# Two hybrid layers: attention, gated linear attention, retention and gated feed-forward

A Trainium2 kernel in Tile, and a series of changes to it. Each change is traced through the code, then its result is given.

The kernel runs two layers over 512 positions and 1024 features, with activations held in 128-partition tiles of the 65-slot `slots` pool. Weights stream as numbered units from `wall` through six `wr` buffers. ScalarE copies each into a high part in `wh`, VectorE subtracts to give a low part in `wl`, and TensorE forms each weight product with three matmuls. `unit()` hands out units strictly by count, so `_plan` and `_layout` must agree with the order in which `layer` asks for them; in each layer, two groups of 14 units each form a seven-product block scheme in `pair_group`. Generators in `queue` and closures in `pend` are emitted between matmuls by `tick` and `flush`, and Tile derives the semaphores from the order in which the code emits the accesses.

## The inputs

The reference program's inputs, by name, type and shape:

~~~text
x: float32 [1, 512, 1024]
c: float32 [1, 1024]
norm1_g: float32 [2, 1024]
norm2_g: float32 [2, 1024]
w_ada: float32 [2, 1024, 6144]
b_ada: float32 [2, 6144]
w_in: float32 [2, 1024, 5140]
w_gla_a2: float32 [2, 16, 256]
b_gla_a: float32 [2, 256]
b_fox_f: float32 [2, 4]
ret_norm_g: float32 [2, 512]
gla_norm_g: float32 [2, 128]
q_norm_g: float32 [2, 128]
k_norm_g: float32 [2, 128]
w_br: float32 [2, 3, 512, 1024]
w_mg: float32 [2, 1024, 3072]
b_mg: float32 [2, 3072]
w_o: float32 [2, 1024, 1024]
w_up: float32 [2, 1024, 5632]
w_conv: float32 [2, 3, 2816]
b_conv: float32 [2, 2816]
w_down: float32 [2, 2816, 1024]
~~~

## The kernel

This version passes the check below. Parts that the changes do not touch are left out, as marked.

~~~python
from contextlib import ExitStack
import concourse.bass as bass
import concourse.tile as tile
from concourse import mybir
from concourse._compat import with_exitstack
F32 = mybir.dt.float32
F32R = mybir.dt.float32r
BF16 = mybir.dt.bfloat16
AF = mybir.ActivationFunctionType
ALU = mybir.AluOpType
AX = mybir.AxisListType
E_ = ("e", 0)
P0 = ("p", 0)
P1 = ("p", 1)
P2 = ("p", 2)
L = 2
W0, W1, W2 = 10, 5, 10
K0, K1 = 2, 5
GB0 = 8
S0, S1, S2, S3 = 5, 2, 10, 8
NA = 3
D = 1024
S = 512
NH = 4
HD = 128
DFF = 2816
KD = D // 128
KFF = DFF // 128
NB = S // 128
EPS = 1e-6
GKW = 276
UW = 1024
PC = {}
# ... lines 34 to 38 left out
NP = _o
CC = {}
# ... lines 41 to 45 left out
NC = _o
H0 = slice(0, S // 2)
H1 = slice(S // 2, S)
def _plan():
    v, w = [], [0]
    def plain(n):
        for _ in range(n):
            v.append(("r", w[0]))
            w[0] += 1
    def pair():
        b = w[0]
        a11, a21, a22, a12 = ((b + 2 * i, b + 2 * i + 1) for i in range(4))
        for i in range(2):
            v.append(("r", a11[i]))
        for i in range(2):
            v.append(("s", a21[i], a21[i], a22[i], ALU.add))
        for i in range(2):
            v.append(("s", a11[i], a21[i], a11[i], ALU.subtract))
        for i in range(2):
            v.append(("r", a12[i]))
        for i in range(2):
            v.append(("s", a12[i], a12[i], a11[i], ALU.subtract))
        for i in range(2):
            v.append(("s", a11[i], a22[i], a11[i], ALU.subtract))
        for i in range(2):
            v.append(("r", a22[i]))
        w[0] += 8
    for _ in range(L):
        plain(8 + 3 + 2)
        pair()
        pair()
        plain(12 + 36 + 8 + 6 + 2 * (KFF - 3) + KFF)
    lim, m = [0], 0
    for t in v:
        m = max([m] + [i + 1 for i in t[1:4] if isinstance(i, int)])
        lim.append(m)
    return v, lim
@with_exitstack
def tile_hybrid_layers(ctx: ExitStack, tc: tile.TileContext, xT, cvec, wall, wada, par, a2, cst, tabs, out):
    nc = tc.nc
    PS = bass.MemoryType.PSUM
    const = ctx.enter_context(tc.tile_pool(name="const", bufs=1))
    slots = ctx.enter_context(tc.tile_pool(name="slots", bufs=NSLOT))
    wr_p = ctx.enter_context(tc.tile_pool(name="wr", bufs=6))
    wh_p = ctx.enter_context(tc.tile_pool(name="wh", bufs=5))
    wl_p = ctx.enter_context(tc.tile_pool(name="wl", bufs=5))
    sm_p = ctx.enter_context(tc.tile_pool(name="sm", bufs=2))
    dr_p = ctx.enter_context(tc.tile_pool(name="dr", bufs=2, space=bass.MemoryType.DRAM))
    psm = ctx.enter_context(tc.tile_pool(name="psm", bufs=8 - NA, space=PS))
    psa = ctx.enter_context(tc.tile_pool(name="psa", bufs=NA, space=PS))
    V, A, G, T, Q = nc.vector, nc.scalar, nc.gpsimd, nc.tensor, nc.sync
    def slot(nm, dt=F32):
        return slots.tile([128, S], dt, tag="slot", name=nm)
    def bm(nm="bm"):
        return psm.tile([128, S], F32, tag="m", name=nm)
    live = [0]
    def free(n=1):
        live[0] -= n
    def ba(nm="ba"):
        live[0] += 1
        return psa.tile([128, S], F32, tag="a", name=nm)
    C = const.tile([128, NC], F32, tag="cst", name="cst")
    def cc(n):
        o, w = CC[n]
        return C[:, o:o + w]
    P_l = [const.tile([128, NP], F32, tag=f"par{l}", name=f"par{l}") for l in range(L)]
    def pp(l, n, i=0, w=1):
        o, _ = PC[n]
        return P_l[l][:, o + i:o + i + w]
    mod = [const.tile([128, 48], F32, tag=f"mod{l}", name=f"mod{l}") for l in range(L)]
    der = [const.tile([128, 32], F32, tag=f"der{l}", name=f"der{l}") for l in range(L)]
    a2t = [const.tile([21, 256], F32, tag=f"a2{l}", name=f"a2{l}") for l in range(L)]
    cact = const.tile([128, D], F32, tag="cact", name="cact")
    ones = const.tile([128, 128], F32, tag="ones", name="ones")
    onesr = const.tile([128, 128], F32R, tag="onesr", name="onesr")
    warm = const.tile([128, S], BF16, tag="warm", name="warm")
    x = [slot("x") for _ in range(KD)]
    state = {"prep": 0, "lo": 0, "dma": 0}
    raw, wgt = {}, {}
    plan, wlim = _plan()
    NU = len(plan)
    def dma_to(u):
        while state["dma"] < wlim[min(u, NU)]:
            i = state["dma"]
            raw[i] = wr_p.tile([128, UW], F32, tag="wr", name="wr")
            Q.dma_start(out=raw[i], in_=wall[i])
            state["dma"] += 1
    def prep_hi(u):
        while state["prep"] < min(u, NU):
            i = state["prep"]
            dma_to(i + 1)
            p = plan[i]
            if p[0] == "s":
                prep_lo(i - 1)
                V.tensor_tensor(raw[p[1]], raw[p[2]], raw[p[3]], op=p[4])
            hi = wh_p.tile([128, UW], F32R, tag="wh", name="wh")
            A.copy(hi, raw[p[1]])
            wgt[i] = (hi, None)
            state["prep"] += 1
    def prep_lo(u):
        while state["lo"] < min(u, NU):
            i = state["lo"]
            hi = wgt[i][0]
            lo = wl_p.tile([128, UW], F32R, tag="wl", name="wl")
            V.tensor_tensor(lo, raw[plan[i][1]], hi.bitcast(F32), op=ALU.subtract)
            wgt[i] = (hi, lo)
            state["lo"] += 1
    def prep_to(u):
        prep_hi(u)
        prep_lo(u)
# ... lines 156 to 158 left out
    def ada_dma():
        if ada_jobs and not ada_raw:
            l, b, post = ada_jobs.pop(0)
            r = wr_p.tile([128, D], F32, tag="wr", name="ar")
            Q.dma_start(out=r, in_=wada[l * 48 + b])
            ada_raw.append((l, b, post, r))
    def ada_sum(l, b, r):
        V.scalar_tensor_tensor(out=r, in0=r, scalar=1.0, in1=cact, op0=ALU.mult, op1=ALU.mult,
                               accum_out=mod[l][:, b:b + 1])
    def ada_step():
        if ada_raw:
            l, b, post, r = ada_raw.pop(0)
            ada_sum(l, b, r)
            if post:
                post()
        ada_dma()
    def ada_need(l, sec):
        while any(j[:2] <= (l, sec * 8 + 7) for j in ada_raw + ada_jobs):
            ada_step()
    def ada_fin(l, sec, k0, k1):
        m = mod[l][:, sec * 8 + k0:sec * 8 + k1]
        b = pp(l, "bada", sec * 8 + k0, k1 - k0)
        if sec in (1, 4):
            V.scalar_tensor_tensor(out=m, in0=m, scalar=1.0, in1=b, op0=ALU.add, op1=ALU.add)
            V.tensor_tensor(m, m, pp(l, "g1" if sec == 1 else "g2", k0, k1 - k0), op=ALU.mult)
        else:
            V.tensor_tensor(m, m, b, op=ALU.add)
    for l in range(L):
        for sec in ((0, 1, 2, 3, 4, 5) if l else (2, 3, 4, 5)):
            for b in range(8):
                ada_jobs.append((l, sec * 8 + b, (lambda l=l, sec=sec: ada_fin(l, sec, 0, 8)) if b == 7 else None))
    def setup_layer(l):
        Q.dma_start(out=P_l[l], in_=par[l])
        Q.dma_start(out=a2t[l], in_=a2[l])
    def derive(l):
        d = der[l]
        V.tensor_scalar(d[:, 0:24], pp(l, "bmg", 0, 24), 0.5, None, op0=ALU.mult)
        V.tensor_scalar(d[:, 24:28], pp(l, "retg", 0, 4), 0.5, None, op0=ALU.mult)
        V.tensor_scalar(d[:, 28:29], pp(l, "glag"), 0.5, None, op0=ALU.mult)
        V.tensor_scalar(d[:, 29:30], pp(l, "qg"), float(HD) ** -0.5, None, op0=ALU.mult)
    pend = []
    active = []
    queue = []
    def flush():
        while pend:
            pend.pop(0)()
    def advance(kind):
        for g in list(active):
            t = g[1]
            if g[2] or t[0] != kind:
                continue
            if kind == "p" and live[0] + t[1] > NA:
                return
            if len(t) > 2 and not all(t[2]()):
                return
            g[2] = True
            g[1] = next(g[0], None)
            if g[1] is None:
                active.remove(g)
    def tick(n=1, fl=True):
        for g in active:
            g[2] = False
        if cool[0] > 0:
            cool[0] -= 1
        if queue and len(active) < 8 and cool[0] == 0:
            it, cool[0] = queue.pop(0)
            active.append([it, next(it), False])
        advance("e")
        if fl:
            flush()
        advance("p")
        if ada_on[0] and tickcount[0] % 2 == 1:
            ada_step()
        tickcount[0] += 1
    tickcount = [0]
    cool = [0]
    ada_on = [True]
    def drain():
        flush()
        while active or queue:
            tick(1)
    def mm3(o, wh, wl, ah, al, first, last):
        T.matmul(o, lhsT=wh, rhs=ah, start=first, stop=False)
        T.matmul(o, lhsT=wh, rhs=al, start=False, stop=False)
        T.matmul(o, lhsT=wl, rhs=ah, start=False, stop=last)
    cur = [0]
    depth = [3]
    far = [1]
    def ahead():
        prep_to(cur[0] + depth[0])
        dma_to(cur[0] + depth[0] + far[0])
    def unit():
        u = cur[0]
        prep_to(u + 1)
        cur[0] += 1
        return wgt.pop(u)
    def col_block(act, evac, half=True, ticks=1):
        ahead()
        wh, wl = unit()
        o = bm()
        for kc in range(KD):
            sl = slice(kc * 128, kc * 128 + 128)
            mm3(o, wh[:, sl], wl[:, sl], act[kc][0], act[kc][1], kc == 0, kc == KD - 1)
            if kc == 3:
                tick(ticks)
        pend.append(lambda: evac(o))
        tick(ticks, False)
    HS = (slice(0, S // 2), slice(S // 2, S))
    FULL = slice(0, S)
    def square_acc(k, acc, ts=FULL):
        if k == 0:
            A.activation(acc[:, ts], x[k][:, ts], AF.Square)
        else:
            t = slot("sq")
            A.activation(t[:, ts], x[k][:, ts], AF.Square)
            V.tensor_tensor(acc[:, ts], acc[:, ts], t[:, ts], op=ALU.add)
    class Norm:
        def __init__(self, acc):
            self.acc = acc
            self.ps = bm("nrm")
            self.pb = bm("nrmb")
            self.rb = slot("rb")
            self.v = sm_p.tile([128, 4], F32, tag="v", name="v")
            self.r = sm_p.tile([128, 4], F32, tag="r", name="r")
        def sums(self, b0, b1):
            for b in range(b0, b1):
                T.matmul(self.ps[:, b:b + 1], lhsT=self.acc[:, b * 128:b * 128 + 128], rhs=ones[:, 0:1],
                         start=True, stop=True)
            v, r = self.v[:, b0:b1], self.r[:, b0:b1]
            V.tensor_scalar(v, self.ps[:, b0:b1], 1.0 / D, EPS, op0=ALU.mult, op1=ALU.add)
            G.tensor_tensor(r, v, cc("mhalf").to_broadcast([128, b1 - b0]), op=ALU.pow)
        def spread(self, b0, b1, copy=True):
            for b in range(b0, b1):
                T.matmul(self.pb[:, b * 128:b * 128 + 128], lhsT=self.r[:, b:b + 1].to_broadcast([128, 128]),
                         rhs=cc("ident"), start=True, stop=True)
            if copy:
                self.copy(b0, b1)
        def copy(self, b0, b1):
            ts = slice(b0 * 128, b1 * 128)
            A.copy(self.rb[:, ts], self.pb[:, ts])
    def h_alloc():
        return [(slot("hhi", F32R), slot("hlo", F32R)) for _ in range(KD)]
# ... lines 301 to 313 left out
    def h_b(l, sec, k, t, h, ts):
        Bcol = mod[l][:, sec * 8 + k:sec * 8 + k + 1]
        V.scalar_tensor_tensor(out=h[k][1][:, ts], in0=t[:, ts], scalar=Bcol, in1=h[k][0][:, ts].bitcast(F32),
                               op0=ALU.add, op1=ALU.subtract)
    def ada0_load(k):
        for i in (1, 0):
            for q in range(2):
                ada0[k, i, q] = slot("ad")
                Q.dma_start(out=ada0[k, i, q], in_=wada[i * 8 + k, :, q * S:q * S + S])
    def ada0_part(kc, i):
        part = sm_p.tile([128, 2], F32, tag="part", bufs=4, name="part")
        for q in range(2):
            r = ada0[kc, i, q]
            V.scalar_tensor_tensor(out=r, in0=r, scalar=1.0, in1=cact[:, q * S:q * S + S], op0=ALU.mult,
                                   op1=ALU.mult, accum_out=part[:, q:q + 1])
        return part
    def ada0_fin(kc, i, part, E):
        m = mod[0][:, i * 8 + kc:i * 8 + kc + 1]
        E.tensor_tensor(m, part[:, 0:1], part[:, 1:2], op=ALU.add)
        E.tensor_tensor(m, m, pp(0, "bada", i * 8 + kc), op=ALU.add)
        if i:
            E.tensor_scalar(m, m, 1.0, None, op0=ALU.add)
            E.tensor_tensor(m, m, pp(0, "g1", kc), op=ALU.mult)
    def ada0_sum(kc, i, E=G):
        ada0_fin(kc, i, ada0_part(kc, i), E)
    def head_group(l, sec, nm, h, half):
        live[0] += NA
        GB = GB0 if not half else 6
        depth[0] = 1
        banks = [psa.tile([128, S], F32, tag="a", name="ga") for _ in range(NA)] + [bm() for _ in range(GB - NA)]
# ... lines 344 to 384 left out
            def hc(n=1):
                for _ in range(n):
                    if hq:
                        kc, hf = hq.pop(0)
                        hp.append((kc, hf, h_a(l, sec, kc, nm.rb, h, HS[hf])))
                    if hp and (len(hp) > 1 or not hq):
                        kc, hf, t = hp.pop(0)
                        h_b(l, sec, kc, t, h, HS[hf])
# ... lines 393 to 412 left out
    def tail_blocks(js, n, wof, act, upd, sq, acc, nxt):
# ... lines 414 to 421 left out
                    def f(hf=hf, j=j, kc=kc):
                        wh, wl = wof(j, kc)
                        mm3(os[j, hf][:, HS[hf]], wh, wl, act[kc][0][:, HS[hf]], act[kc][1][:, HS[hf]], kc == 0, kc == n - 1)
                        if kc == n - 1:
                            upd(j, os[j, hf], HS[hf])
                            sq(j, acc, HS[hf])
# ... lines 428 to 432 left out
        for i, f in enumerate(t):
# ... lines 434 to 439 left out
            if i == S1:
                prep_to(cur[0] + 1)
                dma_to(cur[0] + 4)
            if i == S3:
                prep_to(cur[0] + 2)
        return nm
    def split(src, nm, scale=None):
        hi = slot(nm + "h", F32R)
        lo = slot(nm + "l", F32R)
        if scale is None:
            A.copy(hi, src)
            V.tensor_tensor(lo, src, hi.bitcast(F32), op=ALU.subtract)
        else:
            A.activation(hi, src, AF.Copy, scale=scale)
            V.scalar_tensor_tensor(out=lo, in0=src, scalar=scale, in1=hi.bitcast(F32), op0=ALU.mult, op1=ALU.subtract)
        return hi, lo
    def layer(l, nm, h):
        R = {}
        def qk_norm(i):
            raw_t = R["qk", i]
            sq = slot("qsq")
            yield E_
            A.activation(sq, raw_t, AF.Square)
            yield E_
            sh, sl = split(sq, "qs")
            yield P1
            ps = ba("qn")
            T.matmul(ps, lhsT=onesr, rhs=sh, start=True, stop=False)
            T.matmul(ps, lhsT=onesr, rhs=sl, start=False, stop=True)
            yield E_
            y, t, v = slot("qy"), sq, slot("qv")
            A.activation(y, ps, AF.Ln, bias=cc("eps"), scale=1.0 / HD)
# ... lines 472 to 474 left out
            G.tensor_tensor(t, t, v, op=ALU.mult)
            yield E_
            free()
            V.scalar_tensor_tensor(out=y, in0=t, scalar=1.5, in1=y, op0=ALU.add, op1=ALU.mult)
            g = der[l][:, 29:30] if i < 4 else pp(l, "kg")
            V.scalar_tensor_tensor(out=raw_t, in0=raw_t, scalar=g, in1=y, op0=ALU.mult, op1=ALU.mult)
            R["qn", i] = True
        banks = head_group(l, 0, nm, h, l > 0)
        ada_on[0] = False
        if l == 0:
            setup_layer(1)
            derive(1)
        def qk_evac(i):
            def f(o):
                R["qk", i] = slot("qk")
                if i % 2:
                    A.copy(R["qk", i], o)
                else:
                    V.tensor_copy(R["qk", i], o)
                queue.append((qk_norm(i), 2))
            return f
        A.preload_act_table_set("natural_log_exp_and_others")
        for i, o in enumerate(banks):
            qk_evac(i)(o)
        ahead()
        free(NA)
        tabd = sm_p.tile([128, 4], F32, tag="tabd", name="tabd")
        V.tensor_tensor(tabd, mod[l][:, 4:8], mod[l][:, 0:4], op=ALU.subtract)
        tt = {}
        def t_item(k):
            yield E_
            ta, tb = slot("ta"), slot("tb")
            c, d = tks.pop((l, k)), tks.pop((l, k + 4))
            bd = mod[l][:, k + 4:k + 5]
            V.tensor_tensor(ta[:, H0], c[:, H1], c[:, H0], op=ALU.subtract)
            V.scalar_tensor_tensor(out=ta[:, H1], in0=d[:, H1], scalar=bd, in1=ta[:, H0], op0=ALU.add,
                                   op1=ALU.subtract)
            V.scalar_tensor_tensor(out=tb[:, H0], in0=d[:, H1], scalar=tabd[:, k:k + 1], in1=c[:, H1], op0=ALU.add,
                                   op1=ALU.subtract)
            V.scalar_tensor_tensor(out=tb[:, H1], in0=d[:, H0], scalar=bd, in1=ta[:, H1], op0=ALU.add,
                                   op1=ALU.subtract)
            yield E_
            ah, bh = slot("tah", F32R), slot("tbh", F32R)
            A.copy(ah, ta)
            A.copy(bh, tb)
            yield E_
            al, bl = slot("tal", F32R), slot("tbl", F32R)
            V.tensor_tensor(al, ta, ah.bitcast(F32), op=ALU.subtract)
            V.tensor_tensor(bl, tb, bh.bitcast(F32), op=ALU.subtract)
            tt[k, 1], tt[k, 2] = (ah, al, 0), (ah, al, 256)
            tt[k, 3], tt[k, 4] = (bh, bl, 0), (bh, bl, 256)
        def pair_group(done):
            flush()
            while live[0] > NA - 1:
                tick()
            q = {}
            for k in range(4):
                q[k, 11], q[k, 12] = (*h[k], 0), (*h[k], 256)
                q[k, 21], q[k, 22] = (*h[k + 4], 0), (*h[k + 4], 256)
            bA, bB = [bm(), bm()], [bm(), bm()]
            o11, o12, o21, o22 = ([slot("pr"), slot("pr")] for _ in range(4))
            def prod(banks, key, first, evac):
                ahead()
                us = [unit()]
                ahead()
                us.append(unit())
                for t in range(2):
                    for k in range(4):
                        ah, al, o = q[k, key] if key > 4 else tt[k, key]
                        ts = slice(o + t * 128, o + t * 128 + 128)
                        wh, wl = us[k // 2]
                        ws = slice((k % 2) * S, (k % 2) * S + S)
                        T.matmul(banks[t], lhsT=ah[:, ts], rhs=wh[:, ws], start=first and k == 0, stop=False,
                                 skip_group_check=True)
                        T.matmul(banks[t], lhsT=ah[:, ts], rhs=wl[:, ws], start=False, stop=False,
                                 skip_group_check=True)
                        T.matmul(banks[t], lhsT=al[:, ts], rhs=wh[:, ws], start=False, stop=k == 3,
                                 skip_group_check=True)
                        if k == 1:
                            tick()
                    pend.append(lambda t=t: evac(t))
                    tick(1, False)
            prod(bA, 11, True, lambda t: A.copy(o11[t], bA[t]))
            while len(tt) < 16:
                tick()
            prod(bB, 1, True, lambda t: A.copy(o22[t], bB[t]))
            prod(bA, 2, False, lambda t: A.copy(o12[t], bA[t]))
            while live[0] > NA - 1:
                tick()
            bC = [bm(), ba()]
            def e11(t):
                V.tensor_tensor(o11[t], o11[t], bC[t], op=ALU.add)
                if t:
                    free()
            prod(bC, 21, True, e11)
            prod(bB, 22, False, lambda t: V.tensor_tensor(o12[t], o12[t], bB[t], op=ALU.add))
            prod(bA, 3, False, lambda t: V.tensor_tensor(o22[t], o22[t], bA[t], op=ALU.add))
            def e21(t):
                A.copy(o21[t], bA[t])
                if t:
                    done(o11 + o12, o21 + o22)
            prod(bA, 4, False, e21)
        def tok_group(nunits, kper, width, evac):
            flush()
            os = [bm() for _ in range(NB)]
            k = 0
            for _ in range(nunits):
                ahead()
                wh, wl = unit()
                for kk in range(min(kper, KD - k)):
                    ws = slice(kk * width, kk * width + width)
                    for b in range(NB):
                        bs = slice(b * 128, b * 128 + 128)
                        o = os[b][:, 0:width]
                        T.matmul(o, lhsT=h[k][0][:, bs], rhs=wh[:, ws], start=k == 0, stop=False)
                        T.matmul(o, lhsT=h[k][0][:, bs], rhs=wl[:, ws], start=False, stop=False)
                        T.matmul(o, lhsT=h[k][1][:, bs], rhs=wh[:, ws], start=False, stop=k == KD - 1)
                    k += 1
                    if kk == 0:
                        tick()
                tick(1, False)
            for b in range(NB):
                pend.append(lambda b=b: evac(b, os[b]))
        def gk_evac(b, o):
            if b == 0:
                R["gk"] = [slot("gk"), slot("gk")]
                R["sml"] = sm_p.tile([128, NB, 20], F32, tag="sml", name="sml")
            A.copy(R["gk"][b // 2][:, (b % 2) * 256:(b % 2) * 256 + 256], o[:, 0:256])
            V.tensor_copy(R["sml"][:, b, :], o[:, 256:276])
            if b == NB - 1:
                queue.append((gates_item(), 1))
                queue.append((la_item(0), 1))
                queue.append((la_item(1), 1))
                for hh in range(NH):
                    for ib in range(NB):
                        queue.append((fox_item(hh, ib), 1 + ib // 2))
        def gates_item():
            yield P1
            ps = ba("smT")
            for b in range(NB):
                T.transpose(ps[0:20, b * 128:b * 128 + 128], in_=R["sml"][:, b, :], identity=cc("ident"))
            yield E_
            gl = slot("glrT")
            V.memset(gl[0:32, :], 1.0)
# ... lines 619 to 626 left out
            V.tensor_scalar(m[0:4], gl[0:4], fb, 0.0, op0=ALU.add, op1=ALU.min)
            yield E_
            R["glrT"] = gl
            V.tensor_tensor(m[0:4], m[0:4], e[0:4], op=ALU.subtract)
# ... lines 631 to 638 left out
            cd = dr_p.tile([NH, S], F32, tag="cumd", name="cumd")
            G.dma_start(out=cd, in_=cum[0:NH])
            cb = [slot("cumb") for _ in range(NH)]
            for hh in range(NH):
                G.dma_start(out=cb[hh], in_=cd[hh:hh + 1, None, :].to_broadcast([1, 128, S]))
            yield E_
            R["cumc"] = sm_p.tile([128, 16], F32, tag="cumc", name="cumc")
            V.tensor_copy(R["cumc"], pc[:, 0:16])
# ... lines 647 to 651 left out
        def la_item(bp):
# ... lines 653 to 679 left out
            an = sm_p.tile([128, 8], F32, tag=f"an{bp}", name="an")
# ... lines 681 to 686 left out
        def fox_item(hh, ib):
# ... lines 688 to 694 left out
            st = sm_p.tile([128, 3], F32, tag="fst", bufs=6, name="fst")
# ... lines 696 to 724 left out
        def rot_evac(nm, i):
            def f(o):
                r = slot(nm)
                t = slot("rt")
                V.tensor_tensor(t[0:64], o[64:128], R["sin"][0:64], op=ALU.mult)
                V.tensor_tensor(t[64:128], o[0:64], R["sin"][64:128], op=ALU.mult)
                V.tensor_tensor(r, o, R["cos"], op=ALU.mult)
                G.tensor_tensor(r, r, t, op=ALU.add)
                R[nm, i] = r
            return f
        def gate_evac(nm, i):
            def f(o):
                g = slot(nm)
                A.activation(g, o, AF.Tanh, scale=0.5)
                V.scalar_tensor_tensor(out=g, in0=g, scalar=1.0, in1=o, op0=ALU.add, op1=ALU.mult)
                R[nm, i] = g
            return f
        def gq_evac(i):
            def f(o):
                R["gq", i] = slot("gq")
                A.activation(R["gq", i], o, AF.Copy, scale=0.125)
            return f
        R["st"] = {}
        def kv_item(p, half):
# ... lines 749 to 773 left out
            R["std", p, half] = True
        def head_out(br, hh, os, rs, mean, gain, gate):
            for b in range(NB):
                o = os[:, b * 128:b * 128 + 128]
                if mean is None:
                    V.tensor_scalar(o, o, rs[:, b:b + 1], None, op0=ALU.mult)
                else:
                    V.tensor_scalar(o, o, mean[:, b:b + 1], rs[:, b:b + 1], op0=ALU.add, op1=ALU.mult)
                    V.tensor_tensor(o, o, gate[b][:, hh * 128:hh * 128 + 128], op=ALU.mult)
            yield P1
            pt = ba("oT")
            for b in range(NB):
                T.transpose(pt[:, b * 128:b * 128 + 128], in_=os[:, b * 128:b * 128 + 128], identity=cc("ident"))
            yield E_
            if mean is not None:
                R["br", br, hh] = split(pt, "ob", gain)
                free()
                return
            V.scalar_tensor_tensor(out=os, in0=pt, scalar=gain, in1=gate, op0=ALU.mult, op1=ALU.mult)
            free()
            yield E_
            R["br", br, hh] = split(os, "ob")
        def gla_item(hh):
            p, e = hh // 2, hh % 2
            yield ("p", 1, lambda: [("std", p, 1) in R, ("gq", p) in R])
            po = ba("go")
            for n in range(8):
                r0 = (n % 2) * 64
                T.matmul(po[r0:r0 + 64, (n // 2) * 128:(n // 2) * 128 + 128],
                         lhsT=R["gq", p][e * 64:e * 64 + 64, n * 64:n * 64 + 64],
                         rhs=R["st"][p, n // 4][e * 64:e * 64 + 64, (n % 4) * 128:(n % 4) * 128 + 128],
                         start=True, stop=True)
            yield E_
            os, dump = slot("gos"), slot("gsq")
            st = sm_p.tile([128, 8], F32, tag="gst", bufs=4, name="gst")
# ... lines 809 to 812 left out
            free()
            yield E_
            V.tensor_scalar(st[:, 0:4], st[:, 0:4], 1.0 / HD, EPS, op0=ALU.mult, op1=ALU.add)
            G.tensor_tensor(st[:, 4:8], st[:, 0:4], cc("mhalf").to_broadcast([128, 4]), op=ALU.pow)
            yield ("e", 0, lambda: [("gg", hh) in R])
            yield from head_out(1, hh, os, st[:, 4:8], None, der[l][:, 28:29], R["gg", hh])
        def ret_item(hh, jb):
            w = S - jb * 128
            yield ("p", 1, lambda: [("rq", hh) in R, ("rk", hh) in R, ("rv", NB - 1) in R, ("dec", hh) in R])
            ps = ba("rs")
            T.matmul(ps[:, 0:w], lhsT=R["rk", hh][:, jb * 128:jb * 128 + 128], rhs=R["rq", hh][:, jb * 128:S],
                     start=True, stop=True)
            yield E_
            pt = slot("rP")
            V.tensor_tensor(pt[:, 0:w], ps[:, 0:w], R["dec", hh][:, 0:w], op=ALU.mult)
# ... lines 828 to 837 left out
            if jb < NB - 1:
                return
            yield E_
            os, dump = slot("ros"), slot("rsq")
            st = sm_p.tile([128, 12], F32, tag="rst", bufs=4, name="rst")
# ... lines 843 to 845 left out
            free()
            yield E_
            V.tensor_scalar(st[:, 0:4], st[:, 0:4], -1.0 / HD, None, op0=ALU.mult)
            for b in range(NB):
                A.activation(dump[:, b * 128:b * 128 + 128], os[:, b * 128:b * 128 + 128], AF.Square,
                             bias=st[:, b:b + 1], accum_out=st[:, 4 + b:5 + b])
            yield E_
            V.tensor_scalar(st[:, 4:8], st[:, 4:8], 1.0 / HD, EPS, op0=ALU.mult, op1=ALU.add)
            G.tensor_tensor(st[:, 8:12], st[:, 4:8], cc("mhalf").to_broadcast([128, 4]), op=ALU.pow)
            yield from head_out(0, hh, os, st[:, 8:12], st[:, 0:4], der[l][:, 24 + hh:25 + hh], R["rg"])
        for i in range(len(banks), 8):
            col_block(h, qk_evac(i))
        for k in range(4):
            queue.append((t_item(k), 1))
        far[0] = 3
        tok_group(3, 3, GKW, gk_evac)
        col_block(h, gq_evac(0))
        col_block(h, gq_evac(1))
        def fg_done(f, g):
            for b in range(NB):
                R["fv", b], R["gv", b] = f[b], g[b]
            for p in range(2):
                for half in range(2):
                    queue.append((kv_item(p, half), 1))
        def r_done(v, g):
            R["rg"] = []
            for b in range(NB):
                t = slot("rg")
                A.activation(t, g[b], AF.Tanh, scale=0.5)
                V.scalar_tensor_tensor(out=t, in0=t, scalar=1.0, in1=g[b], op0=ALU.add, op1=ALU.mult)
                R["rv", b] = v[b]
                R["rg"].append(t)
# ... lines 878 to 881 left out
        pair_group(r_done)
        tt.clear()
        far[0] = 1
        for i in range(4):
            col_block(h, rot_evac("rq", i))
# ... lines 887 to 889 left out
            R["dec", hh] = slot("dec")
            Q.dma_start(out=R["dec", hh], in_=tabs[2 + hh])
        for hh in range(NH):
            for jb in range(NB):
                queue.append((ret_item(hh, jb), 1))
        for i in range(4):
            col_block(h, gate_evac("gg", i))
        for hh in range(NH):
            queue.append((gla_item(hh), 2))
        ada_on[0] = True
        mixed = [None] * KD
        ma = [None] * KD
        order = (2, 1, 0)
        for bi, br in enumerate(order):
            if bi == 2:
                for k in range(KD):
                    x[k] = slot("x")
                    Q.dma_start(out=x[k], in_=xT[k * 128:k * 128 + 128, :] if l == 0 else xs[k])
                for _ in range(200):
                    if not (queue or active):
                        break
                    tick()
            while ("br", br, NH - 1) not in R:
                tick()
            for pr in range(KD // 2):
                gts = {}
                def sg_evac(i, j, gts=gts):
                    def f(o):
                        g = slot("mg")
                        A.activation(g, o, AF.Tanh, scale=0.5, bias=der[l][:, i * 8 + j:i * 8 + j + 1])
                        gts[j] = g
                    return f
                for j in (2 * pr, 2 * pr + 1):
                    col_block(h, sg_evac(br, j))
                ahead()
                wh, wl = unit()
                for jj in range(2):
                    j = 2 * pr + jj
                    o = bm()
                    for kc in range(NH):
                        sl = slice((jj * 4 + kc) * 128, (jj * 4 + kc) * 128 + 128)
                        bh, bl = R["br", br, kc]
                        mm3(o, wh[:, sl], wl[:, sl], bh, bl, kc == 0, kc == NH - 1)
                    def y_evac(o=o, j=j, bi=bi, gts=gts):
                        if bi == 0:
                            mixed[j] = slot("mix")
                            V.scalar_tensor_tensor(out=mixed[j], in0=gts[j], scalar=1.0, in1=o, op0=ALU.add,
                                                   op1=ALU.mult)
                        else:
                            g = gts[j]
                            V.scalar_tensor_tensor(out=g, in0=g, scalar=1.0, in1=o, op0=ALU.add, op1=ALU.mult)
                            V.tensor_tensor(mixed[j], mixed[j], g, op=ALU.add)
                            if bi == 2:
                                ma[j] = split(mixed[j], "mx", 0.5)
                    if jj:
                        tick(1, False)
                    pend.append(y_evac)
        flush()
        drain()
        h.clear()
        def updater(sec):
            def f(j, o, ts=FULL):
                V.scalar_tensor_tensor(out=x[j][:, ts], in0=o[:, ts], scalar=mod[l][:, sec * 8 + j:sec * 8 + j + 1],
                                       in1=x[j][:, ts], op0=ALU.mult, op1=ALU.add)
            return f
# ... lines 955 to 957 left out
        NT = 3
        for j in range(KD - NT):
            def up_evac(o, j=j):
                upd(j, o)
                square_acc(j, acc2)
            col_block(ma, up_evac)
        tw = {}
        depth[0] = 1
        for j in range(KD - NT, KD):
            tw[j] = unit()
            ahead()
        ada_need(l, 3)
        ada_need(l, 4)
        h2 = h_alloc()
        def first_h(sec, ll, hh):
            return lambda nm: h_b(ll, sec, 0, h_a(ll, sec, 0, nm.rb, hh, HS[0]), hh, HS[0])
        nm2 = tail_blocks(range(KD - NT, KD), KD,
                          lambda j, kc: (tw[j][0][:, kc * 128:kc * 128 + 128], tw[j][1][:, kc * 128:kc * 128 + 128]),
                          ma, upd, square_acc, acc2, first_h(3, l, h2))
        act = [None] * KFF
        def ff_evac(j, pu, pg):
            t = slot("fu")
            A.activation(t, pu, AF.Identity, bias=pp(l, "cb", j), scale=pp(l, "cw2", j))
            V.scalar_tensor_tensor(out=t[:, 1:S], in0=pu[:, 0:S - 1], scalar=pp(l, "cw1", j), in1=t[:, 1:S],
                                   op0=ALU.mult, op1=ALU.add)
            V.scalar_tensor_tensor(out=t[:, 2:S], in0=pu[:, 0:S - 2], scalar=pp(l, "cw0", j), in1=t[:, 2:S],
                                   op0=ALU.mult, op1=ALU.add)
            A.activation(t, t, AF.Silu)
            V.tensor_tensor(t, t, pg, op=ALU.mult)
            act[j] = split(t, "fa")
# ... lines 988 to 994 left out
            def pu_evac(o, hold=hold):
                hold["u"] = o
            def pg_evac(o, hold=hold, j=j):
                ff_evac(j, hold["u"], o)
# ... lines 999 to 1003 left out
        def upd5(j, o, ts=FULL):
            upd5x(j, o, ts)
            if l < L - 1:
                if j not in xs:
                    xs[j] = dr_p.tile([128, S], F32, tag=f"xs{j}", bufs=1, name="xs")
                G.dma_start(out=xs[j][:, ts], in_=x[j][:, ts])
# ... lines 1010 to 1013 left out
        def wd(j, kc):
            f = j * KFF + kc
            if f // 8 not in got:
                ahead()
                got[f // 8] = unit()
            sl = slice((f % 8) * 128, (f % 8) * 128 + 128)
            return got[f // 8][0][:, sl], got[f // 8][1][:, sl]
        def store(j, ts=FULL):
            Q.dma_start(out=out[j * 128:j * 128 + 128, ts], in_=x[j][:, ts])
        for j in range(KD if last else KD - 1):
            o = bm()
            for kc in range(KFF):
                wh, wl = wd(j, kc)
                mm3(o, wh, wl, act[kc][0], act[kc][1], kc == 0, kc == KFF - 1)
                if kc % 4 == 3:
                    tick()
            def dn_evac(o=o, j=j):
                upd5(j, o)
                if last:
                    store(j)
                else:
                    square_acc(j, acc3)
            pend.append(dn_evac)
        flush()
        if last:
            return None, None
        ada_need(l + 1, 0)
        ada_need(l + 1, 1)
        hn = h_alloc()
        depth[0] = 1
        return tail_blocks([KD - 1], KFF, wd, act, upd5, square_acc, acc3, first_h(0, l + 1, hn)), hn
    with tc.manual_schedule():
# ... lines 1046 to 1061 left out
        def heat(n):
            for _ in range(n):
                T.matmul(wps, lhsT=warm[:, 0:128], rhs=warm, start=True, stop=True)
        pc = [bm("cb"), bm("cb")]
        for i in range(2):
            T.matmul(pc[i], lhsT=ones[0:1, :], rhs=crow[i][0:1, :], start=True, stop=True)
        heat(W0)
        acc = slot("acc")
        for k in range(KD):
            square_acc(k, acc)
            if k in (K0, K1):
                i = int(k == K1)
                A.activation(cact[:, i * S:i * S + S], pc[i], AF.Silu)
        part = ada0_part(0, 1)
        nm = Norm(acc)
        nm.sums(0, 4)
        heat(W1)
        ada0_fin(0, 1, part, V)
        ada0_sum(0, 0, V)
        nm.spread(0, 4, False)
        heat(W2)
        for l in range(L):
            nm, h = layer(l, nm, h)
NSLOT = 65
def _layout(inputs):
    import numpy as np
    f = {k: np.asarray(v) for k, v in inputs.items()}
    w_in = f["w_in"]
    offs = {}
    o = 0
    for n, w in (("rq", 512), ("rk", 512), ("rv", 512), ("rg", 512), ("gq", 256), ("gk", 256), ("gv", 512),
                 ("glr", 16), ("gg", 512), ("fq", 512), ("fk", 512), ("fv", 512), ("ff", 4)):
        offs[n] = (o, o + w)
        o += w
    def blk(w, j):
        m = w[:, j * 128:(j + 1) * 128]
        return m.reshape(-1, 128, 128)
    units = []
    def put(tiles):
        units.append(np.concatenate(list(tiles), axis=1))
    for l in range(L):
# ... lines 1103 to 1105 left out
        flat = [blk(qk, b)[k] for k in range(KD) for b in range(gb)]
        for i in range(0, len(flat), 8):
            put(flat[i:i + 8])
        for b in range(gb, 8):
            put(blk(qk, b))
        def tok(w, kper):
            wd = w.shape[1]
            for k0 in range(0, KD, kper):
                t = [w[k * 128:(k + 1) * 128] for k in range(k0, min(k0 + kper, KD))]
                n = sum(a.shape[1] for a in t)
                if n < UW:
                    t.append(np.zeros((128, UW - n), np.float32))
                put(t)
        def cols(w):
            for j in range(w.shape[1] // 128):
                put(blk(w, j))
        def quarters(a, b):
            hk = KD // 2
            for w, k0 in ((a, 0), (b, 0), (b, hk), (a, hk)):
                for k in (k0, k0 + 2):
                    put([w[k * 128:k * 128 + 128], w[k * 128 + 128:k * 128 + 256]])
        tok(np.concatenate([sec["gk"], sec["ff"], sec["glr"]], axis=1), 3)
        cols(sec["gq"])
        quarters(sec["fv"], sec["gv"])
        quarters(sec["rv"], sec["rg"])
        cols(sec["rq"])
        cols(sec["rk"])
        cols(sec["gg"])
        for br in (2, 1, 0):
            wg = f["w_mg"][l][:, br * D:(br + 1) * D]
            wb = f["w_br"][l, br]
            for pr in range(KD // 2):
                put(blk(wg, 2 * pr))
                put(blk(wg, 2 * pr + 1))
                put(list(blk(wb, 2 * pr)) + list(blk(wb, 2 * pr + 1)))
        cols(f["w_o"][l])
        wu = f["w_up"][l][:, :DFF]
        wg = f["w_up"][l][:, DFF:]
        grp = [blk(w, j) for j in range(3) for w in (wu, wg)]
        flat = [grp[b][k] for k in range(KD) for b in range(6)]
        for i in range(0, 48, 8):
# ... lines 1147 to 1150 left out
        tiles = [t for j in range(KD) for t in blk(f["w_down"][l], j)]
        for i in range(0, len(tiles), 8):
            put(tiles[i:i + 8])
    wall = np.stack(units)
    wada = np.ascontiguousarray(f["w_ada"].transpose(0, 2, 1)).reshape(L * 48, 128, D)
    par = np.zeros((L, 128, NP), np.float32)
    def pcol(l, n, v):
        a, w = PC[n]
        par[l, :, a:a + w] = v.reshape(w, 128).T
# ... lines 1160 to 1176 left out
    def cput(n, v):
        a, w = CC[n]
        cst[:, a:a + w] = v
# ... lines 1180 to 1208 left out
def kernel(**inputs):
# ... lines 1210 to 1216 left out
    args = [nc.dram_tensor(n, a.shape, _mybir.dt.from_np(a.dtype), kind="ExternalInput").ap() for n, a in arrays.items()]
    out = nc.dram_tensor("out", (D, S), _mybir.dt.float32, kind="ExternalOutput").ap()
# ... lines 1219 to 1223 left out
~~~

## The check

Each version is built for the chip and then run in the instruction-level simulator with its race detector on. The run must end, and the outputs must be finite and agree with the reference within bounds. A version can fail by a data race (a PSUM bank conflict among them), a semaphore race, a deadlock, NaN or inf, wrong values, a read of memory that it has not written, or a refusal by the build. The simulator fills memory that was never written with NaN and refuses most reads of bytes that still belong to an earlier tile. Tile gives a tile its slot at its first write; tiles of one tag take their slots in the order in which the code first writes them, while other ready work may be reordered; a deadlock over slots is found when the kernel is built.

## Change 1, to the kernel above

~~~diff
--- before.py
+++ after.py
@@ -124,6 +124,9 @@
     raw, wgt = {}, {}
     plan, wlim = _plan()
     NU = len(plan)
+    def dbg(*a):
+        if DBG:
+            print(*a, tickcount[0], "unit", cur[0])
     def dma_to(u):
         while state["dma"] < wlim[min(u, NU)]:
             i = state["dma"]
@@ -230,6 +233,8 @@
         if ada_on[0] and tickcount[0] % 2 == 1:
             ada_step()
         tickcount[0] += 1
+        if DBG:
+            print("T", tickcount[0], len(active), len(queue), live[0], cur[0], [g[0].__name__ for g in active])
     tickcount = [0]
     cool = [0]
     ada_on = [True]
@@ -501,8 +506,8 @@
         tabd = sm_p.tile([128, 4], F32, tag="tabd", name="tabd")
         V.tensor_tensor(tabd, mod[l][:, 4:8], mod[l][:, 0:4], op=ALU.subtract)
         tt = {}
-        def t_item(k):
-            yield E_
+        tmid = {}
+        def t_sum(k):
             ta, tb = slot("ta"), slot("tb")
             c, d = tks.pop((l, k)), tks.pop((l, k + 4))
             bd = mod[l][:, k + 4:k + 5]
@@ -513,11 +518,12 @@
                                    op1=ALU.subtract)
             V.scalar_tensor_tensor(out=tb[:, H1], in0=d[:, H0], scalar=bd, in1=ta[:, H1], op0=ALU.add,
                                    op1=ALU.subtract)
-            yield E_
             ah, bh = slot("tah", F32R), slot("tbh", F32R)
             A.copy(ah, ta)
             A.copy(bh, tb)
-            yield E_
+            tmid[k] = ta, tb, ah, bh
+        def t_low(k):
+            ta, tb, ah, bh = tmid.pop(k)
             al, bl = slot("tal", F32R), slot("tbl", F32R)
             V.tensor_tensor(al, ta, ah.bitcast(F32), op=ALU.subtract)
             V.tensor_tensor(bl, tb, bh.bitcast(F32), op=ALU.subtract)
@@ -550,13 +556,12 @@
                                  skip_group_check=True)
                         T.matmul(banks[t], lhsT=al[:, ts], rhs=wh[:, ws], start=False, stop=k == 3,
                                  skip_group_check=True)
-                        if k == 1:
+                        if k == 1 and t:
+                            flush()
+                        elif k == 1:
                             tick()
                     pend.append(lambda t=t: evac(t))
-                    tick(1, False)
             prod(bA, 11, True, lambda t: A.copy(o11[t], bA[t]))
-            while len(tt) < 16:
-                tick()
             prod(bB, 1, True, lambda t: A.copy(o22[t], bB[t]))
             prod(bA, 2, False, lambda t: A.copy(o12[t], bA[t]))
             while live[0] > NA - 1:
@@ -574,7 +579,9 @@
                 if t:
                     done(o11 + o12, o21 + o22)
             prod(bA, 4, False, e21)
-        def tok_group(nunits, kper, width, evac):
+        TS = [lambda: t_sum(0), lambda: (t_sum(1), t_low(0)), lambda: (t_sum(2), t_low(1)),
+              lambda: (t_sum(3), t_low(2)), lambda: t_low(3)]
+        def tok_group(nunits, kper, width, evac, extra):
             flush()
             os = [bm() for _ in range(NB)]
             k = 0
@@ -855,12 +862,13 @@
             yield from head_out(0, hh, os, st[:, 8:12], st[:, 0:4], der[l][:, 24 + hh:25 + hh], R["rg"])
         for i in range(len(banks), 8):
             col_block(h, qk_evac(i))
-        for k in range(4):
-            queue.append((t_item(k), 1))
         far[0] = 3
-        tok_group(3, 3, GKW, gk_evac)
+        tok_group(3, 3, GKW, gk_evac, TS)
         col_block(h, gq_evac(0))
+        TS.pop(0)()
         col_block(h, gq_evac(1))
+        for f in TS:
+            f()
         def fg_done(f, g):
             for b in range(NB):
                 R["fv", b], R["gv", b] = f[b], g[b]
@@ -899,8 +907,9 @@
         ada_on[0] = True
         mixed = [None] * KD
         ma = [None] * KD
-        order = (2, 1, 0)
+        order = (2, 0, 1)
         for bi, br in enumerate(order):
+            dbg("mg", bi, br)
             if bi == 2:
                 for k in range(KD):
                     x[k] = slot("x")
@@ -911,6 +920,7 @@
                     tick()
             while ("br", br, NH - 1) not in R:
                 tick()
+            dbg("mg start", bi, br)
             for pr in range(KD // 2):
                 gts = {}
                 def sg_evac(i, j, gts=gts):
@@ -1083,6 +1093,7 @@
         for l in range(L):
             nm, h = layer(l, nm, h)
 NSLOT = 65
+DBG = 0
 def _layout(inputs):
     import numpy as np
     f = {k: np.asarray(v) for k, v in inputs.items()}
@@ -1131,7 +1142,7 @@
         cols(sec["rq"])
         cols(sec["rk"])
         cols(sec["gg"])
-        for br in (2, 1, 0):
+        for br in (2, 0, 1):
             wg = f["w_mg"][l][:, br * D:(br + 1) * D]
             wb = f["w_br"][l, br]
             for pr in range(KD // 2):
~~~

The change turns the queued `t_item` into direct `t_sum`/`t_low` calls run from `TS`, removes ticks from `prod` and the `tt` wait from `pair_group`, swaps the last two branches in `order` and `_layout`, and adds debug prints. Two things are to be checked: whether every `evac` is emitted before a later `prod` writes its bank, and whether `tt` holds all 16 entries before `pair_group` reads it.

`prod` writes `banks[0]` in half `t` = 0 and `banks[1]` in half `t` = 1, and appends `evac(t)` to `pend` after each half. The second half calls `flush()` at `k == 1`, and the first half calls `tick()` there, which flushes too. So `evac(0)` is emitted inside its own `prod` and `evac(1)` no later than the first half of the next. The tightest reuse is key 3 followed by key 4, both on `bA`. Key 3's `evac(0)` stands ahead of every key 4 matmul, and its `evac(1)` is emitted during key 4's first half, before `bA[1]` is written again. Other bank reuses have at least one whole `prod` between them.

`tok_group` accepts `extra` without popping it, so `TS` keeps five entries. One runs after `gq_evac(0)`'s block, and the loop runs four after the second block. Each `t_low(k)` follows the `t_sum(k)` that stores `tmid[k]`, and writes four keys, which makes 16 before the pair callbacks are even defined.

`order` and `_layout` both read (2, 0, 1), the loop `while ("br", br, NH - 1) not in R` still ticks until the last head of the branch is there, and `DBG = 0` silences the prints.

Verdict: it passes the check.

Result: the version passed the check.

## Change 2, on top of change 1

~~~diff
--- before.py
+++ after.py
@@ -233,8 +233,6 @@
         if ada_on[0] and tickcount[0] % 2 == 1:
             ada_step()
         tickcount[0] += 1
-        if DBG:
-            print("T", tickcount[0], len(active), len(queue), live[0], cur[0], [g[0].__name__ for g in active])
     tickcount = [0]
     cool = [0]
     ada_on = [True]
@@ -587,6 +585,7 @@
             k = 0
             for _ in range(nunits):
                 ahead()
+                extra.pop(0)()
                 wh, wl = unit()
                 for kk in range(min(kper, KD - k)):
                     ws = slice(kk * width, kk * width + width)
@@ -907,7 +906,7 @@
         ada_on[0] = True
         mixed = [None] * KD
         ma = [None] * KD
-        order = (2, 0, 1)
+        order = (2, 1, 0)
         for bi, br in enumerate(order):
             dbg("mg", bi, br)
             if bi == 2:
@@ -1142,7 +1141,7 @@
         cols(sec["rq"])
         cols(sec["rk"])
         cols(sec["gg"])
-        for br in (2, 0, 1):
+        for br in (2, 1, 0):
             wg = f["w_mg"][l][:, br * D:(br + 1) * D]
             wb = f["w_br"][l, br]
             for pr in range(KD // 2):
~~~

The change makes `tok_group` run one entry of `extra` per unit, puts the branch order back to (2, 1, 0) in the kernel and in `_layout`, and drops a debug print. Two things are to be checked: whether each `TS` entry runs exactly once, in order, before `pair_group` reads `tt`, and whether `order` takes the `w_mg` and `w_br` units in the sequence that `_layout` packs them.

`TS` is built afresh in each call of `layer` and has five entries. `tok_group(3, 3, GKW, gk_evac, TS)` passes that list itself, and its loop makes three trips, so `extra.pop(0)()` removes and runs `t_sum(0)`, then `t_sum(1), t_low(0)`, then `t_sum(2), t_low(1)`. After the first `gq` block `TS.pop(0)()` runs `t_sum(3), t_low(2)`. One entry is left, and `for f in TS` runs `t_low(3)`. That is 3 + 1 + 1 = 5 entries, each once and in order, with every `tmid[k]` stored before it is popped. The four `t_low` calls write 16 keys of `tt`, all ahead of the pair products.

Each branch makes four trips over `pr`, and each trip takes two gate units through `col_block` and one through `unit()`. This is 12 units a branch and 36 in all, as `plain` counts. `_layout` puts `2 * pr`, `2 * pr + 1` and the joined `wb` tiles in that same sequence, and both loops now read (2, 1, 0), so every unit meets its own branch.

Verdict: it passes the check.

Result: the version passed the check.

## Change 3, to the kernel above

~~~diff
--- before.py
+++ after.py
@@ -1083,6 +1083,7 @@
         for l in range(L):
             nm, h = layer(l, nm, h)
 NSLOT = 65
+DBG = 0
 def _layout(inputs):
     import numpy as np
     f = {k: np.asarray(v) for k, v in inputs.items()}
@@ -1131,7 +1132,7 @@
         cols(sec["rq"])
         cols(sec["rk"])
         cols(sec["gg"])
-        for br in (2, 1, 0):
+        for br in (2, 0, 1):
             wg = f["w_mg"][l][:, br * D:(br + 1) * D]
             wb = f["w_br"][l, br]
             for pr in range(KD // 2):
~~~

The change adds a module constant `DBG` and makes `_layout` pack the `w_mg` and `w_br` units for branches in the order 2, 0, 1. Two things are to be checked: whether the branch sequence in `order` inside `layer` agrees with the sequence in which `wall` now holds those units, and whether each `unit()` there still meets the unit kind that `_plan` counts at that position.

`unit()` returns `wgt.pop(u)` for the running count `cur[0]`; it names no matrix, so position alone decides which weights arrive. `layer` still has `order = (2, 1, 0)`, and each branch takes four trips of three units, 12 in all. `_layout` puts the same 12 units per branch, but for branches 2, 0, 1. The first 12 agree. For the next 12 the kernel works on branch 1 while `wall` holds branch 0, and for the last 12 the reverse.

In the second group `sg_evac(1, j)` applies branch 1's bias to columns of branch 0's `w_mg`, and `R["br", 1, kc]` is multiplied by branch 0's `w_br`. These are mismatched operands, not terms of one sum in another order, so `mixed` is wrong in two of its three terms.

All 36 positions are plain "r" units of eight 128-wide tiles, so kinds, shapes, slots and waits still fit and nothing is refused. `DBG` is read nowhere. Both layers finish with finite but wrong outputs.

Verdict: it gives wrong values.

Result: the version gave wrong values.

~~~text
output 0 (1, 512, 1024): relative error 1.408e+00 (under 2e-2 is asked for); farthest at (0, 149, 256): 86.507568359375 for -124.4654769897461
~~~

## Change 4, on top of change 2

~~~diff
--- before.py
+++ after.py
@@ -233,6 +233,8 @@
         if ada_on[0] and tickcount[0] % 2 == 1:
             ada_step()
         tickcount[0] += 1
+        if DBG:
+            print("T", tickcount[0], len(active), len(queue), live[0])
     tickcount = [0]
     cool = [0]
     ada_on = [True]
@@ -554,12 +556,13 @@
                                  skip_group_check=True)
                         T.matmul(banks[t], lhsT=al[:, ts], rhs=wh[:, ws], start=False, stop=k == 3,
                                  skip_group_check=True)
-                        if k == 1 and t:
-                            flush()
-                        elif k == 1:
+                        if k == 1:
                             tick()
                     pend.append(lambda t=t: evac(t))
+                    tick(1, False)
             prod(bA, 11, True, lambda t: A.copy(o11[t], bA[t]))
+            while len(tt) < 16:
+                tick()
             prod(bB, 1, True, lambda t: A.copy(o22[t], bB[t]))
             prod(bA, 2, False, lambda t: A.copy(o12[t], bA[t]))
             while live[0] > NA - 1:
~~~

The change restores to `prod` the tick at `k == 1` for both halves and the closing `tick(1, False)`, to `pair_group` the loop that ticks until `tt` has 16 entries, and adds a debug print. Two things are to be checked: whether `tt` is already full when `while len(tt) < 16` is reached, and whether each pending `evac` is flushed before the next matmul into its bank.

All five `TS` entries are called directly: three by `extra.pop(0)()` in `tok_group`, one after the first `gq` block, one in `for f in TS`. The four `t_low` calls each store four keys, so `len(tt)` is 16 before any `prod`. The restored loop `while len(tt) < 16` therefore makes zero trips in the first pair. `tt.clear()` stands after `pair_group(r_done)`, so the second pair finds 16 as well.

`tick(1, False)` after `pend.append` skips `flush()`, so that evacuation stays in `pend`. The next flush comes no later than the `tick()` at `k == 1` of the following half. `evac(0)` is thus emitted in its own `prod`'s second half, and `evac(1)` no later than the next call's first half, which writes only `banks[0]`. Keys 3 and 4 share `bA` back to back: `bA[0]` is read before key 4 starts, and `bA[1]` before key 4's second half.

The extra ticks may start items that take `psa` banks, but `live[0] + t[1] > NA` bounds them, and `while live[0] > NA - 1` still precedes `ba()`. The print is guarded by `DBG = 0`.

Verdict: it passes the check.

Result: the version passed the check.
